# A change to a kernel

A Trainium2 kernel in raw Bass. Each change is traced through the code before it is run; then its result is given, and at the end why.

## The inputs

From the reference program:

~~~python
D_MODEL = 2048
BATCH = 1
SEQ = 256
DEPTH = 2
ROPE_THETA = 10000.0
RMS_EPS = 1e-6
DIFF_SUBLN_EPS = 1e-5
A_HEAD_DIM = 128
A_HEADS = D_MODEL // 256
A_WIDTH = A_HEADS * A_HEAD_DIM
MOBA_BLOCK = 256
MOBA_TOPK = 3
MOBA_Q_CHUNK = 64
B_HEAD_DIM = 128
B_HEADS = D_MODEL // 512
B_WIDTH = 2 * B_HEADS * B_HEAD_DIM
DENSE_Q_BLOCK = 128
EVEN_IN = 3 * A_WIDTH + 3 * B_WIDTH
EVEN_OUT = A_WIDTH + B_WIDTH
C_HEAD_DIM = 64
C_Q_HEADS = D_MODEL // C_HEAD_DIM
C_KV_HEADS = C_Q_HEADS // 8
C_WINDOW = 128
C_Q_WIDTH = C_Q_HEADS * C_HEAD_DIM
C_KV_WIDTH = C_KV_HEADS * C_HEAD_DIM
ODD_IN = C_Q_WIDTH + 2 * C_KV_WIDTH
FFN_HIDDEN = -(-8 * D_MODEL // (3 * 256)) * 256
N_EVEN = (DEPTH + 1) // 2
N_ODD = DEPTH // 2
N_MOD = 6
kernel_name = "hybrid_moba_diff_swa_adaln_trunk"
_drawn_inputs = setup_inputs
def setup_inputs(seed: int = 0) -> dict:
    key = jax.random.key(seed)
    ks = jax.random.split(key, 17)
    def nrm(k, shape, s):
        return jax.random.normal(k, shape, jnp.float32) * s
    return {
        "x": nrm(ks[0], (BATCH, SEQ, D_MODEL), 1.0),
        "c": nrm(ks[1], (BATCH, D_MODEL), 1.0),
        "ada_w": nrm(ks[2], (DEPTH, D_MODEL, N_MOD * D_MODEL), 0.5 * D_MODEL ** -0.5),
        "ada_b": nrm(ks[3], (DEPTH, N_MOD * D_MODEL), 0.02),
        "ab_w_in": nrm(ks[4], (N_EVEN, D_MODEL, EVEN_IN), D_MODEL ** -0.5),
        "ab_w_out": nrm(ks[5], (N_EVEN, EVEN_OUT, D_MODEL), EVEN_OUT ** -0.5),
        "diff_lambda": nrm(ks[6], (N_EVEN, 4, B_HEAD_DIM), 0.1),
        "diff_subln": 1.0 + nrm(ks[7], (N_EVEN, 2 * B_HEAD_DIM), 0.02),
        "swa_w_in": nrm(ks[8], (N_ODD, D_MODEL, ODD_IN), D_MODEL ** -0.5),
        "swa_b_in": nrm(ks[9], (N_ODD, ODD_IN), 0.02),
        "swa_w_out": nrm(ks[10], (N_ODD, C_Q_WIDTH, D_MODEL), C_Q_WIDTH ** -0.5),
        "swa_b_out": nrm(ks[11], (N_ODD, D_MODEL), 0.02),
        "swa_sinks": nrm(ks[12], (N_ODD, C_Q_HEADS), 0.5),
        "ffn_w_in": nrm(ks[13], (DEPTH, D_MODEL, 2 * FFN_HIDDEN), D_MODEL ** -0.5),
        "ffn_w_out": nrm(ks[14], (DEPTH, FFN_HIDDEN, D_MODEL), FFN_HIDDEN ** -0.5),
        "final_norm": 1.0 + nrm(ks[15], (D_MODEL,), 0.02),
    }
def setup_inputs(seed=0):
    import zlib
    import numpy as np
    out = dict(_drawn_inputs(seed))
    spreads = {}
    factors = {'diff_subln': 8.0,
     'swa_b_in': 8.0,
     'swa_b_out': 8.0,
     'swa_sinks': 8.0,
     'final_norm': 2.741}
    for name, (base, spread) in spreads.items():
        noise = np.random.default_rng([zlib.crc32(name.encode()), seed]).standard_normal(out[name].shape)
        drawn = base * np.exp(spread * noise) if base else spread * noise
        out[name] = jnp.asarray(drawn.astype(out[name].dtype))
    for name, factor in factors.items():
        out[name] = (out[name] * factor).astype(out[name].dtype)
    return out
~~~

## The kernel

This version passes the check below. Parts that the changes do not touch are left out, as marked.

~~~python
from contextlib import ExitStack
import numpy as np
import concourse.bass as bass
from concourse import mybir
ALU = mybir.AluOpType
ACT = mybir.ActivationFunctionType
F32 = mybir.dt.float32
F32R = mybir.dt.float32r
BF16 = mybir.dt.bfloat16
AX_X = mybir.AxisListType.X
ds = bass.ds
P = 128
D = 2048
SEQ = 256
TT = SEQ // P
NT = 512
KT = D // P
NB = D // NT
HID = 5632
HB = 256
ADA_COLS = 6 * D
RAW = 4
PAIRS = 4
# ... lines 24 to 31 left out
LO_CREDIT = 2 * RAW
USED_CREDIT = PAIRS
ADA_CREDIT = START_SLOTS
EVAC_CREDIT = 2
HT_CREDIT = 2
class Phase:
    def __init__(self, prev, n, blocks, pairs, ada, src=None, src0=0, evacs=None, lag=0):
        self.n, self.blocks, self.pairs, self.ada, self.lag = n, blocks, pairs, ada, lag
        self.evacs = blocks if evacs is None else evacs
        self.quads = blocks * pairs // 2
        self.src, self.src0 = src, src0
        self.quad0 = prev.quad0 + prev.n * prev.quads if prev else 0
        self.block0 = prev.block0 + prev.n * prev.evacs if prev else 0
# ... lines 45 to 49 left out
    def pair(self, i, p):
        return 2 * self.quad0 + i * (2 * self.quads) + p
# ... lines 52 to 61 left out
        last = max(u for u in range(self.quads) if u % RAW == t % RAW)
        return self.quads - last + t
    def used(self, i, b):
# ... lines 65 to 88 left out
C_PE = {0: "scores", 3: "pT01", 4: "pT23", 6: "out", 7: "yT"}
# ... lines 90 to 97 left out
AB_OUT_ORDER = [(b, p) for b in range(2) for p in range(6)] + [(b, p) for b in range(2) for p in (6, 7)] + \
               [(b, p) for b in range(2, 4) for p in range(8)]
C_OUT_ORDER = [(b, p) for b in range(4) for p in range(4)] + [(b, p) for b in range(4) for p in range(4, 8)]
# ... lines 101 to 106 left out
def kernel_program(nc, T):
# ... lines 108 to 116 left out
    AB_OUT = phase(1, 4, 8, 7, src="ab_out", lag=7)
    FFN = []
    C_KV = C_Q = C_OUT = None
    for layer in range(2):
# ... lines 121 to 129 left out
        if layer == 0:
            C_KV = phase(1, 1, 8, 0, src="swa_in")
            C_Q = phase(4, 1, 8, 0, src="swa_in", src0=4)
            C_OUT = phase(1, 4, 8, 0, src="swa_out", evacs=8)
    assert chain[-1].ada0 == 96
    with ExitStack() as ctx:
        def sb(name, shape, dt=F32):
            return ctx.enter_context(nc.sbuf_tensor(name, shape, dt))
        def sem(name):
            return ctx.enter_context(nc.semaphore(name))
# ... lines 140 to 142 left out
        hT_hi = sb("hT_hi", [P, KT, SEQ], F32R)
        hT_lo = sb("hT_lo", [P, KT, SEQ], F32R)
        raw = sb("raw", [P, RAW, 4, NT])
        w_hi = sb("w_hi", [P, PAIRS, 2, NT], F32R)
        w_lo = sb("w_lo", [P, PAIRS, 2, NT], F32R)
        ada_raw = sb("ada_raw", [P, ADA_RAW, 4, NT])
        spare = sb("spare", [P, 2048])
# ... lines 150 to 165 left out
        rstd = sb("rstd", [P, 8])
# ... lines 167 to 173 left out
        ps = ctx.enter_context(nc.psum_tensor("ps", [P, 8 * 512], F32))
        def bank(b, n=1):
            return ps[:, b * 512:(b + n) * 512]
# ... lines 177 to 189 left out
        kT_c = spare[:, :].rearrange("p (g s) -> p g s", g=8)
# ... lines 191 to 193 left out
        upd = work[:, 2048:3072].rearrange("p (t n) -> p t n", t=TT)
        bias_o = ada_raw[:, 0, 3, :]
        half_c = [ada_raw[:, 0, 1:3, :]] + [work[:, a:a + 1024].rearrange("p (t n) -> p t n", t=TT) for a in (2048, 3072, 0)]
        xn = work[:, :].rearrange("p (t n) -> p t n", t=TT)
        mod_row = mod[:, :, :, :].rearrange("p l v k -> p (l v k)")
        ada_slot = [ada_raw[:, 0, :, :].rearrange("p a n -> p (a n)"),
                    ada_raw[:, 1, :, :].rearrange("p a n -> p (a n)"), spare[:, :], gate[:, :]]
# ... lines 201 to 208 left out
        final_landed = sem("final_norm_landed")
# ... lines 210 to 214 left out
        lo_ready = sem("lo_ready")
        pair_used = sem("pair_used")
        evacuated = sem("evacuated")
        s_setup = sem("setup_done")
        s_silu_c = sem("silu_c_done")
        lam_exp = sem("lam_exp_done")
        ada_done = sem("ada_tile_done")
        mods_ready = sem("mods_ready")
        ssq_done = sem("ssq_done")
# ... lines 224 to 229 stand in the diff
        ms_half = [sem(f"mean_square_done{t}") for t in range(TT)]
        root_half = [sem(f"root_done{t}") for t in range(TT)]
        rstd_last = sem("rstd_done_last_tile")
        xn_dve = [sem(f"xn_done_dve{t}") for t in range(TT)]
        xn_act = sem("xn_done_act")
# ... lines 235 to 278 left out
        def _(sp):
# ... lines 280 to 288 left out
            def weights(ph, i, t):
                sp.wait_ge(lo_ready, LO_CREDIT + 2 * (ph.quad(i, t) - ph.raw_distance(t) + 1))
                sp.dma_start(raw[:, t % RAW, :, :].rearrange("p a n -> p (a n)"),
                             T[ph.src][ph.src0 + i * ph.quads + t]).then_inc(raw_landed[t % RAW], 16)
            def body(ph, i, first=False):
                for t in range(ph.quads):
                    weights(ph, i, t)
                    for a in ph.ada_after(t):
                        if ph is FFN[1][0][0] and first and a == 0:
                            sp.wait_ge(evacuated, EVAC_CREDIT + C_OUT.block0 + 5)
# ... lines 299 to 314 left out
            for n, ph in enumerate(chain):
                if ph is START or ph is AB0:
                    continue
                if chain[n - 1].quads % RAW:
                    sp.wait_ge(lo_ready, LO_CREDIT + 2 * ph.quad0)
                body(ph, 0, True)
                repeat(sp, 1, ph.n, lambda i: body(ph, i))
            for n in range(4):
                sp.wait_ge(xn_done, 4 + n + 1)
                half = slice(n % 2 * (D // 2), (n % 2 + 1) * (D // 2))
                sp.dma_start(T["out"][:, n // 2, half], xn[:, n // 2, half]).then_inc(out_landed, 16)
            sp.wait_ge(out_landed, 64)
        @block.gpsimd
        def _(pool):
            pool.sem_inc(lo_ready, LO_CREDIT)
            pool.sem_inc(pair_used, USED_CREDIT)
            pool.sem_inc(ada_done, ADA_CREDIT)
            pool.sem_inc(evacuated, EVAC_CREDIT)
# ... lines 333 to 339 left out
            for c in range(5):
                if c == 0:
                    pool.wait_ge(xT_done, 8)
                else:
                    pool.wait_ge(evacuated, EVAC_CREDIT + C_KV.block0 + c)
                pool.dma_start(bias_c, T["swa_b_in"][c].partition_broadcast(P)).then_inc(bias_landed, 16)
            for n in range(NB):
                if n:
                    pool.wait_ge(evacuated, EVAC_CREDIT + C_OUT.block0 + n)
                pool.dma_start(bias_o, T["swa_b_out"][n].partition_broadcast(P)).then_inc(bo_landed, 16)
            pool.wait_ge(evacuated, EVAC_CREDIT + FFN[1][0][1].block0)
            pool.dma_start(spare[:, :], T["final_norm"].partition_broadcast(P)).then_inc(final_landed, 16)
        @block.scalar
        def _(act):
            def hi(ph, i, p):
                t = p // 2
                if p % 2 == 0:
                    act.wait_ge(raw_landed[t % RAW], 16 * ph.raw_fills(i, t))
                act.wait_ge(pair_used, ph.pair(i, p) + 1)
                nc.scalar.activation(w_hi[:, p % PAIRS, :, :], raw[:, t % RAW, 2 * (p % 2):2 * (p % 2) + 2, :],
                                     ACT.Copy).then_inc(hi_ready, 1)
            def square_tile(j, t):
                return nc.scalar.activation(squared[:, t, ds(j * NT, NT)], x[:, t, ds(j * NT, NT)], ACT.Square,
                                            accum_out=squares[:, t, ds(j, 1)])
            def square(j, ready):
# ... lines 365 to 375 stand in the diff
                nc.scalar.activation(rstd[:, 3:4], ssq[:, 3:4], ACT.Sqrt).then_inc(root_half[1], 1)
                if n == 4:
                    return
                act.wait_ge(rstd_last, n)
                for c in range(2, 4):
                    nc.scalar.activation(xn[:, 1, c * NT:(c + 1) * NT], x[:, 1, c * NT:(c + 1) * NT], ACT.Copy,
                                         scale=rstd[:, 1:2]).then_inc(xn_act, 1)
            def norm_out(n, nxt):
                shift, scale = mod[:, n // 2, 3 * (n % 2), :], mod[:, n // 2, 3 * (n % 2) + 1, :]
                def modulate(c):
                    act.wait_ge(xT_done, 4 * (n - 1) + c + 1)
                    for k in range(2):
                        kt = 4 * c + k
                        o = ps[:, kt * SEQ:(kt + 1) * SEQ]
                        last = nc.scalar.activation(o, o, ACT.Identity, bias=shift[:, kt:kt + 1],
                                                    scale=scale[:, kt:kt + 1])
                    last.then_inc(mod_act, 1)
                def halve(c):
                    act.wait_ge(mod_act, 4 * (n - 1) + c + 1)
                    act.wait_ge(mod_dve, 4 * (n - 1) + c + 1)
                    nc.scalar.activation(xT_hi[:, 4 * c:4 * c + 4, :],
                                         bank(2 * c, 2).rearrange("p (k s) -> p k s", k=4), ACT.Copy).then_inc(xh_done, 1)
# ... lines 398 to 403 left out
                hi(nxt, 0, 2)
                hi(nxt, 0, 3)
# ... lines 406 to 408 left out
            def copy_qT(u):
                act.wait_ge(qT_done, u + 1)
                nc.scalar.activation(qT, bank(4, 2).rearrange("p (h s) -> p h s", h=4), ACT.Copy).then_inc(qT_copied, 1)
            def copy_kT(u):
                act.wait_ge(kT_done, u + 1)
                nc.scalar.activation(kT, bank(6, 2).rearrange("p (h s) -> p h s", h=4), ACT.Copy).then_inc(kT_copied, 1)
            def copy_v(u):
                act.wait_ge(pair_used, UNIT[u][0].used(UNIT[u][1], 2) if u else USED_CREDIT + AB0.pair(0, 22))
# ... lines 417 to 430 left out
            def copy_pT(dst, done):
                act.wait_ge(pT_done, done)
                nc.scalar.activation(dst, bank(7)[:, 0:384], ACT.Copy).then_inc(pT_act, 1)
            def sub_norm(u):
# ... lines 435 to 443 left out
                nc.scalar.activation(rstd[:, 4:8], ssq[:, 4:8], ACT.Sqrt).then_inc(sub_root, 1)
# ... lines 445 to 456 left out
            nc.scalar.activation(rstd[:, 2:4], ssq[:, 2:4], ACT.Sqrt).then_inc(root_done, 1)
            act.wait_ge(rstd_done, 1)
            def normalise(c):
                for t in range(TT):
                    last = nc.scalar.activation(xn[:, t, c * NT:(c + 1) * NT], x[:, t, c * NT:(c + 1) * NT], ACT.Copy,
                                                scale=rstd[:, t:t + 1])
                last.then_inc(xn_done, 1)
            normalise(0)
            for j in range(8):
# ... lines 466 to 470 left out
                for k in range(2):
                    kt = 2 * j + k
# ... lines 473 to 490 left out
            def ab_stage(stage, u, kind):
# ... lines 492 to 497 left out
                if stage == "norm" and kind == "B":
                    sub_norm(u)
                if stage == "hi":
                    y_hi(u, 4 * u, 4, 6)
            def ab(i, prev):
                for n in range(24):
                    if i > 1 or n:
                        hi(*UNIT[i], n)
# ... lines 506 to 518 left out
            for n in range(32):
                hi(AB_OUT, 0, n)
# ... lines 521 to 523 left out
                ab_stage(TAIL_ACT.get(n), 3, "B")
                if n in (19, 21, 29):
                    j = (19, 21, 29).index(n)
                    square(j, EVAC_CREDIT + AB_OUT.block0 + j + 1)
            def root_table():
# ... lines 529 to 537 stand in the diff
                def silu_step(ph, h0, j, b):
                    blk = ph.block0 + j
                    act.wait_ge(pair_used, USED_CREDIT + 2 * ph.quad0 + 8 * (j + 1))
                    act.wait_ge(evacuated, blk + 1)
                    nc.scalar.activation(silu[:, b, :, :],
                                         bank(2 * b, 2).rearrange("p (t n) -> p t n", t=TT)[:, :, 0:HB],
                                         ACT.Silu).then_inc(silu_done, 1)
                def hidden_hi(h0, j, b):
                    act.wait_ge(hidT_done, HT_CREDIT + h0 + j + 1)
                    nc.scalar.activation(hT_hi[:, ds(2 * j, 2), :], bank(4 + b).rearrange("p (k s) -> p k s", k=2),
                                         ACT.Copy).then_inc(hTh_done, 1)
                for s, (fin, fout) in enumerate(FFN[layer]):
                    def body(i, first=False):
                        for b in range(2):
                            for p in range(8):
                                if not (first and s == 0 and b == 0 and p < AHEAD):
                                    hi(fin, i, 8 * b + p)
                                if first and b == 0:
# ... lines 556 to 562 left out
                    def out_body(i, first=False):
                        for b in range(2):
                            for p in range(fout.pairs):
                                hi(fout, i, b * fout.pairs + p)
                                if first and b == 0:
# ... lines 568 to 571 left out
                                elif s == 2 and p == 5:
                                    square(2 * i + b - 1, EVAC_CREDIT + fout.block0 + 2 * i + b)
                    out_body(0, True)
                    repeat(act, 1, fout.n, out_body)
                    h0 += 2 * fin.n
            to_norm(1, AB_OUT, FFN[0][0][0])
# ... lines 578 to 581 left out
            def c_stages(g):
# ... lines 583 to 598 left out
                for c in range(4):
                    for half, at in ((0, 6), (1, 10)):
                        if g == 8 * (c + 1) + at:
                            act.wait_ge(qT_done, 5 + 2 * c + half)
                            nc.scalar.activation(qT[:, 2 * half:2 * half + 2, :],
                                                 bank(2).rearrange("p (h s) -> p h s", h=2), ACT.Copy).then_inc(qT_copied, 1)
# ... lines 605 to 619 left out
        def _(dve):
            tt = nc.vector.tensor_tensor
            stt = nc.vector.scalar_tensor_tensor
            def lo(ph, i, p):
                dve.wait_ge(hi_ready, ph.pair(i, p) + 1)
                tt(w_lo[:, p % PAIRS, :, :], raw[:, (p // 2) % RAW, 2 * (p % 2):2 * (p % 2) + 2, :],
                   w_hi[:, p % PAIRS, :, :].bitcast(F32), ALU.subtract).then_inc(lo_ready, 1)
            def tile(slot, q):
                nc.vector.scalar_tensor_tensor(
                    out=ada_slot[slot], in0=ada_slot[slot], scalar=1.0, in1=cond[:, :], op0=ALU.mult, op1=ALU.mult,
# ... lines 630 to 639 left out
            def with_bias(layer, vec, n):
                dve.drain()
                tt(mod[:, layer, vec:vec + n, :], mod[:, layer, vec:vec + n, :], ada_bias[:, layer, vec:vec + n, :],
                   ALU.add).then_inc(mods_ready, 1)
            def gate_row(n):
                dve.wait_ge(gate_spread, n + 1)
                nc.vector.tensor_copy(gate[:, :], bank(4, 4)).then_inc(gate_copied, 1)
                dve.drain()
            def first_norm():
                dve.wait_ge(ssq_done, 1)
                nc.vector.tensor_reduce(ssq[:, 0:2], squares[:, :, :], AX_X, ALU.add)
                dve.drain()
                nc.vector.tensor_scalar(ssq[:, 2:4], ssq[:, 0:2], 1.0 / D, RMS_EPS, ALU.mult, ALU.add).then_inc(ms_done, 1)
                dve.wait_ge(root_done, 1)
                nc.vector.reciprocal(rstd[:, 0:2], rstd[:, 2:4]).then_inc(rstd_done, 1)
                dve.drain()
            def mean_square(n, t):
                dve.wait_ge(ssq_half[t], n)
                nc.vector.tensor_reduce(ssq[:, t:t + 1], squares[:, t, :], AX_X, ALU.add)
                dve.drain()
                nc.vector.tensor_scalar(ssq[:, 2 + t:3 + t], ssq[:, t:t + 1], 1.0 / D, RMS_EPS, ALU.mult,
                                        ALU.add).then_inc(ms_half[t], 1)
            def inverse(n, t):
                dve.wait_ge(root_half[t], n)
                last = nc.vector.reciprocal(rstd[:, t:t + 1], rstd[:, 2 + t:3 + t])
                dve.drain()
                return last
# ... lines 667 to 693 stand in the diff
                    dve.wait_ge(xT_done, 4 * (n - 1) + c + 1)
                    for k in range(2, 4):
                        kt = 4 * c + k
                        o = ps[:, kt * SEQ:(kt + 1) * SEQ]
                        last = nc.vector.tensor_scalar(o, o, scale[:, kt:kt + 1], shift[:, kt:kt + 1], ALU.mult, ALU.add)
                    last.then_inc(mod_dve, 1)
                def rest(c):
                    dve.wait_ge(xh_done, 4 * (n - 1) + c + 1)
                    tt(xT_lo[:, 4 * c:4 * c + 4, :], bank(2 * c, 2).rearrange("p (k s) -> p k s", k=4),
                       xT_hi[:, 4 * c:4 * c + 4, :].bitcast(F32), ALU.subtract).then_inc(xl_done, 1)
                dve.drain()
# ... lines 705 to 709 left out
                lo(nxt, 0, 2)
                lo(nxt, 0, 3)
# ... lines 712 to 714 left out
            def rope(dst, src, table, t, heads, d):
                half = d // 2
# ... lines 717 to 719 left out
                tt(tmp[:, :, 0:half], src[:, :, half:d], sin[:, :, 0:half].broadcast_to([P, heads, half]), ALU.mult)
                tt(tmp[:, :, half:d], src[:, :, 0:half], sin[:, :, half:d].broadcast_to([P, heads, half]), ALU.mult)
                tt(dst, src, cos.broadcast_to([P, heads, d]), ALU.mult)
                dve.drain()
                last = tt(dst, dst, tmp, ALU.add)
                return last
            def ab_rope(i, b):
                if i:
                    dve.wait_ge(pair_used, UNIT[i][0].used(UNIT[i][1], b))
                else:
                    dve.wait_ge(pair_used, USED_CREDIT + AB0.pair(0, 23 + b))
                dst, slot = nat_k if b else nat, (i + b) % 2 if i else AB0_SLOT[b + 1]
                for t in range(TT):
                    last = rope(dst[:, t, :].rearrange("p (h d) -> p h d", h=4),
                                bank(2 * slot + t).rearrange("p (h d) -> p h d", h=4), rope_ab, t, 4, 128)
                    dve.drain()
                nc.vector.engine_nop().then_inc(evacuated, 1)
                nc.vector.engine_nop().then_inc(roped, 1)
            def tops(u, scale, c_at=None):
# ... lines 739 to 741 left out
                dve.drain()
                if c_at is None:
                    nc.vector.tensor_scalar(negtop[:, :, :], top[:, :, :], -scale, None, ALU.mult).then_inc(top_done, 1)
# ... lines 745 to 748 left out
                dve.drain()
                for t in range(TT):
                    tt(sinkd[:, t, :], sink, top[:, t, :], ALU.subtract)
                nc.vector.tensor_scalar(negtop[:, :, :], top[:, :, :], -1.0, None, ALU.mult).then_inc(top_done, 1)
            def recip(u, r=0, c=False):
                dve.wait_ge(probs_done, u + 1)
                if c:
                    tt(den[:, :, :], den[:, :, :], sinke[:, :, :], ALU.add)
                    dve.drain()
                nc.vector.reciprocal(rden[:, r, :, :], den[:, :, :])
                dve.drain()
            def combine(u):
# ... lines 761 to 766 left out
                dve.drain()
# ... lines 768 to 773 left out
            def copy_pT(dst, done, b):
                dve.wait_ge(pT_done, done)
                nc.vector.tensor_copy(dst, bank(b)[:, 0:384]).then_inc(pT_dve, 1)
            def y_out(u, kind, r=0):
                dve.wait_ge(o_done, u + 1)
                n, d = (4, 64) if kind == "C" else (4, 128)
                if kind == "B":
                    dve.wait_ge(sub_sq, u - 1)
                    nc.vector.tensor_scalar(ssq[:, 4:8], ssq[:, 4:8], 1.0 / 256, SUBLN_EPS, ALU.mult, ALU.add).then_inc(sub_ms, 1)
                    dve.wait_ge(sub_root, u - 1)
                    nc.vector.reciprocal(rstd[:, 4:8], rstd[:, 4:8])
                    dve.drain()
                    nc.vector.tensor_scalar(rstd[:, 4:8], rstd[:, 4:8], 1.0 - LAMBDA_INIT, None, ALU.mult)
                    dve.drain()
# ... lines 788 to 800 left out
            def y_lo(u, at, n, b):
                dve.wait_ge(yTh_done, u + 1)
                tt(hT_lo[:, ds(at, n), :], ps[:, b * 512:b * 512 + n * SEQ].rearrange("p (k s) -> p k s", k=n),
                   hT_hi[:, ds(at, n), :].bitcast(F32), ALU.subtract).then_inc(yTl_done, 1)
            def setup():
# ... lines 806 to 815 left out
                dve.drain()
                nc.vector.tensor_reduce(lam[:, 0:2], prod, AX_X, ALU.add).then_inc(s_setup, 1)
# ... lines 818 to 822 left out
            for j in range(8):
# ... lines 824 to 839 left out
                dve.drain()
                pair_mods = mod[:, 0, 0:2, 2 * j:2 * j + 2]
                tt(pair_mods, pair_mods, ada_bias[:, 0, 0:2, 2 * j:2 * j + 2], ALU.add).then_inc(mods_ready, 1)
# ... lines 843 to 859 left out
            def ab(i, prev):
                for n in range(24):
# ... lines 862 to 865 left out
                    if i == 1 and n == 3:
                        dve.wait_ge(lam_exp, 1)
                        tt(lam[:, 0:1], lam[:, 3:4], lam[:, 2:3], ALU.subtract)
                        dve.drain()
# ... lines 870 to 888 left out
            def update(j, b, used):
                dve.wait_ge(pair_used, used)
                src = bank(2 * b, 2).rearrange("p (t n) -> p t n", t=TT)
                tt(upd, src, gate[:, ds(j * NT, NT)].unsqueeze(1).broadcast_to([P, TT, NT]), ALU.mult)
                dve.drain()
                xs = x[:, :, ds(j * NT, NT)]
                tt(xs, xs, upd, ALU.add).then_inc(evacuated, 1)
# ... lines 896 to 898 left out
            for n in range(32):
                lo(AB_OUT, 0, n)
# ... lines 901 to 907 left out
                if n in (17, 19, 27):
                    j = (17, 19, 27).index(n)
                    dve.drain()
                    update(j, j % 2, USED_CREDIT + AB_OUT.pair(0, AB_OUT_DONE[j]))
# ... lines 912 to 920 stand in the diff
                def gated(ph, h0, j, b):
                    dve.wait_ge(silu_done, h0 + j + 1)
                    dve.wait_ge(hidT_done, h0 + j + 1)
                    tt(hid[:, b, :, :], bank(2 * b, 2).rearrange("p (t n) -> p t n", t=TT)[:, :, HB:2 * HB],
                       silu[:, b, :, :], ALU.mult).then_inc(evacuated, 1)
                def hidden_lo(h0, j, b):
                    dve.wait_ge(hTh_done, h0 + j + 1)
                    tt(hT_lo[:, ds(2 * j, 2), :], bank(4 + b).rearrange("p (k s) -> p k s", k=2),
                       hT_hi[:, ds(2 * j, 2), :].bitcast(F32), ALU.subtract).then_inc(hTl_done, 1)
                for s, (fin, fout) in enumerate(FFN[layer]):
                    def body(i, first=False):
                        for b in range(2):
                            for p in range(8):
                                n = 8 * b + p
                                if not (first and s == 0 and n < AHEAD):
                                    lo(fin, i, n)
                                if p == 3 and not (first and b == 0):
                                    gated(fin, h0, 2 * i + b - 1, 1 - b)
                                if p == 5 and not (first and b == 0):
                                    hidden_lo(h0, 2 * i + b - 1, 1 - b)
                                if first and s and n == 3:
                                    update(NB - 1, 1, USED_CREDIT + 2 * fin.quad0)
                                ada_behind(fin, i, n)
                    def used(j):
                        return USED_CREDIT + 2 * fout.quad0 + fout.pairs * (j + 1)
                    def out_body(i, first=False):
                        for b in range(2):
                            for p in range(fout.pairs):
                                lo(fout, i, b * fout.pairs + p)
                                if first and b == 0:
# ... lines 951 to 956 left out
                                elif p == 3:
                                    if first and s == 0:
                                        gate_row(1 + 2 * layer)
                                    update(2 * i + b - 1, 1 - b, used(2 * i + b - 1))
# ... lines 961 to 972 left out
            def biased(ph, i, c):
                dve.wait_ge(pair_used, ph.used(i, 0))
                dve.wait_ge(bias_landed, 16 * (c + 1))
                tt(q_c, bank(2 if c == 1 else 0, 2).rearrange("p (t n) -> p t n", t=TT),
                   bias_c.unsqueeze(1).broadcast_to([P, TT, NT]), ALU.add).then_inc(evacuated, 1)
                dve.drain()
            def first_half(b):
                dve.wait_ge(pair_used, USED_CREDIT + C_OUT.pair(0, 4 * b + 4))
                dve.wait_ge(bo_landed, 16 * (b + 1))
                dve.drain()
                tt(half_c[b], bank(0, 2).rearrange("p (t n) -> p t n", t=TT),
                   bias_o.unsqueeze(1).broadcast_to([P, TT, NT]), ALU.add).then_inc(evacuated, 1)
            def c_keys():
                for t in range(TT):
                    rope(k_c[:, t, :, 0, 0:64], q_c[:, t, 0:256].rearrange("p (h d) -> p h d", h=4), rope_c, t, 4, 64)
                    dve.drain()
                    nc.vector.tensor_copy(k_c[:, t, :, 1, 64:128], k_c[:, t, :, 0, 0:64])
                nc.vector.tensor_copy(v_c, q_c[:, :, 256:512]).then_inc(roped, 1)
            def c_stages(g):
# ... lines 992 to 1013 left out
                for c in range(4):
                    if g == 8 * (c + 1) + 3:
                        if c == 0:
                            dve.wait_ge(kT_done, 5)
                        for t in range(TT):
                            last = rope(nat[:, t, :].rearrange("p (h d) -> p h d", h=8),
                                        q_c[:, t, :].rearrange("p (h d) -> p h d", h=8), rope_c, t, 8, 64)
                            if t == 0:
                                dve.drain()
# ... lines 1023 to 1025 left out
            for c in range(4):
                for p in range(8):
                    lo(C_Q, c, p)
                    c_stages(8 * c + p)
            def both_halves(b):
                dve.wait_ge(pair_used, USED_CREDIT + C_OUT.pair(0, 4 * b + 20))
                h = half_c[b]
                dve.drain()
                tt(h, bank(2 * (b % 2), 2).rearrange("p (t n) -> p t n", t=TT), h, ALU.add)
                dve.drain()
                tt(h, h, gate[:, ds(b * NT, NT)].unsqueeze(1).broadcast_to([P, TT, NT]), ALU.mult)
                dve.drain()
                xs = x[:, :, ds(b * NT, NT)]
                tt(xs, xs, h, ALU.add).then_inc(evacuated, 1)
            def last_first_half():
                h, j = half_c[3], slice(3 * NT, 4 * NT)
                tt(h, h, gate[:, j].unsqueeze(1).broadcast_to([P, TT, NT]), ALU.mult)
                dve.drain()
                tt(x[:, :, j], x[:, :, j], h, ALU.add)
                dve.drain()
            for n in range(32):
                lo(C_OUT, 0, n)
                c_stages(32 + n)
                if n == 20:
                    gate_row(2)
                if n in (22, 26, 30):
                    both_halves((n - 22) // 4)
                if n == 24:
# ... lines 1054 to 1069 stand in the diff
            def tr(out, in_):
                return nc.tensor.transpose(out, in_, ident[:, :])
            def pair(ph, i, b, p, slot, hi, lo, q=None, ps0=0, ps1=None):
                q = b * ph.pairs + p if q is None else q
                ps1 = ph.pairs if ps1 is None else ps1
                pe.wait_ge(lo_ready, LO_CREDIT + ph.pair(i, q) + 1)
                for k in range(2):
                    kt = 2 * p + k
                    for t in range(TT):
                        out = bank(2 * slot + t)
                        tok = slice(t * P, (t + 1) * P)
                        mm(out, hi[:, kt, tok], w_hi[:, q % PAIRS, k, :], start=(kt == 2 * ps0), stop=False)
                        mm(out, hi[:, kt, tok], w_lo[:, q % PAIRS, k, :], start=False, stop=False)
# ... lines 1083 to 1096 stand in the diff
                        pe.wait_ge(xn_dve[1], 2 * (n - 1) + c + 1)
                    else:
                        pe.wait_ge(xn_act, 2 * (n - 1) + c - 1)
                    for kt in range(4 * c, 4 * c + 4):
                        last = tr(ps[:, kt * SEQ + t * P:kt * SEQ + (t + 1) * P], xn[:, t, kt * P:(kt + 1) * P])
                    if t:
                        last.then_inc(xT_done, 1)
            def first_blocks(j):
                pe.wait_ge(xn_done, j // 2 + 1)
                if j >= 2:
                    pe.wait_ge(x0l_done, j - 1)
                for k in range(2):
                    kt, at = 2 * j + k, (6 + j % 2) * 512 + k * SEQ
                    for t in range(TT):
                        last = tr(ps[:, at + t * P:at + (t + 1) * P], xn[:, t, kt * P:(kt + 1) * P])
# ... lines 1112 to 1126 left out
            def scores(q, k, prev_mask):
                for h in range(4):
                    s0 = ps[:, 6 * 512 + h * P:6 * 512 + (h + 1) * P]
                    s1 = 4 * 512 + h * SEQ
                    mm(s0, ident_b[:, :], mask_own[:, :], start=True, stop=False)
                    mm(s0, q(h)[:, 0:P], k(h)[:, 0:P], start=False, stop=True)
                    mm(ps[:, s1:s1 + SEQ], q(h)[:, P:SEQ], k(h)[:, 0:SEQ], start=True, stop=False)
                    if prev_mask:
                        mm(ps[:, s1:s1 + P], ident_b[:, :], mask_prev[:, :], start=False, stop=False)
                    last = mm(ps[:, s1 + P:s1 + SEQ], ident_b[:, :], mask_own[:, :], start=False, stop=True)
# ... lines 1137 to 1165 left out
            def ab_stage(stage, u, kind):
# ... lines 1167 to 1183 left out
                if stage == "out":
# ... lines 1185 to 1189 left out
                    outputs([probs[:, h, :] for h in range(0, 4, 2 if B else 1)],
                            lambda h, t: v_ab[:, t, d * h:d * h + d],
                            lambda h: bank(4)[:, d * h:d * h + d], lambda h: bank(5)[:, d * h:d * h + d])
                if stage == "yT":
                    y_transposes(u, y, 4, 6)
            def ab(i, prev):
                for b in range(3):
                    if b == (i > 1):
                        pe.wait_ge(v_copied, i)
                    else:
                        pe.wait_ge(evacuated, EVAC_CREDIT + (2 * i + 1 if b == 2 else 2 * i))
                    for p in range(8):
                        n = 8 * b + p
                        pair(*UNIT[i], b, p, (i + b) % 2, xT_hi, xT_lo)
# ... lines 1204 to 1208 left out
                        if n == AB_Q_AT[i]:
                            q_transposes(i)
                        if n == AB_K_AT[i]:
                            pe.wait_ge(yTl_done, i)
                            k_transposes(i)
# ... lines 1214 to 1220 stand in the diff
                    pe.wait_ge(evacuated, AB_OUT.block(0, b) + 1)
                if n == 12:
                    pe.wait_ge(yTl_done, 4)
                pair(AB_OUT, 0, b, p, b % 2, hT_hi, hT_lo, q=n)
                ab_stage(TAIL_PE.get(n), 3, "B")
                if n == 12:
# ... lines 1227 to 1238 stand in the diff
                                before(i, b, p, first)
# ... lines 1240 to 1245 stand in the diff
                h0 = 22 * layer
                for s, (fin, fout) in enumerate(FFN[layer]):
                    def hid_transposes(j, b):
                        pe.wait_ge(evacuated, EVAC_CREDIT + fin.block0 + j + 1)
                        pe.wait_ge(hTl_done, h0 + j + 1)
# ... lines 1251 to 1255 left out
                    def behind_in(i, b, p, first):
                        if p == 2 and not (first and b == 0):
                            hid_transposes(2 * i + b - 1, 1 - b)
                    def before_out(i, b, p, first):
                        if first and b == 0 and p == fout.pairs - 1:
                            pe.wait_ge(hTl_done, HT_CREDIT + h0 + 2 * fin.n)
                    def behind_out(i, b, p, first):
                        if first and b == 0:
                            if p == 2:
                                hid_transposes(2 * fin.n - 1, 1)
# ... lines 1266 to 1276 stand in the diff
                for k in range(8):
                    for t in range(TT):
                        last = tr(ps[:, 4 * 512 + k * SEQ + t * P:4 * 512 + k * SEQ + (t + 1) * P],
                                  k_c[:, t, k // 2, k % 2, :])
                last.then_inc(kT_done, 1)
            def c_stages(g, part=0):
                for w in range(C_UNITS):
                    u, c, half, stage = 4 + w, w // 2, w % 2, C_PE.get(g - c_base(w))
# ... lines 1285 to 1288 left out
                    pr = probs_c[half]
                    if stage == "scores":
                        pe.wait_ge(qT_copied, 5 + w)
                        pe.wait_ge(kT_copied, 5)
                        scores(lambda h: qT[:, 2 * half + h // 2, :], lambda h: kT_c[:, 2 * c + h % 2, :], True)
# ... lines 1294 to 1303 left out
                    if stage == "out":
# ... lines 1305 to 1307 left out
                        outputs([pr[:, h, :] for h in range(4)], lambda h, t: v_c[:, t, 64 * c:64 * c + 64],
                                lambda h: bank(3)[:, 64 * h:64 * h + 64],
                                lambda h: bank(3)[:, 256 + 64 * h:256 + 64 * h + 64])
# ... lines 1311 to 1316 left out
                for c in range(4):
                    for half, at in ((0, 2), (1, 6)):
                        if g == 8 * (c + 1) + at:
                            pe.wait_ge(roped, 10 + c)
                            if c:
                                pe.wait_ge(pT_dve, 2 * (4 + 2 * c - 2 + half))
                            for h in range(2):
                                for t in range(TT):
                                    last = tr(bank(2)[:, h * SEQ + t * P:h * SEQ + (t + 1) * P],
                                              nat[:, t, (2 * half + h) * P:(2 * half + h + 1) * P])
                            last.then_inc(qT_done, 1)
            for c in range(4):
                for p in range(8):
                    if p == 0:
                        if c:
                            c_stages(8 * c, 1)
# ... lines 1333 to 1339 stand in the diff
                if n == 16:
                    spread_gate(2, G1[1])
                if k == 0 and n != 20:
                    pe.wait_ge(evacuated, EVAC_CREDIT + C_OUT.block0 + (4 + max(b - 1, 0) if late else b))
                if b == 0:
                    pe.wait_ge(yTl_done, 5 + p)
# ... lines 1346 to 1352 stand in the diff
    k = w.shape[0]
    t = w.reshape(k // 512, 4, P, blocks, NT)
    return np.ascontiguousarray(t.transpose(3, 0, 2, 1, 4)).reshape(-1, P, 4 * NT)
def rope_table(dim):
    freq = np.float32(10000.0) ** (-np.arange(0, dim, 2, dtype=np.float32) / np.float32(dim))
# ... lines 1358 to 1361 left out
def layouts(i):
# ... lines 1363 to 1365 left out
    first = ab[[order[2], order[0], order[1]]].reshape(3, 4, P, 2, 2 * NT).transpose(1, 3, 0, 2, 4).reshape(12, 2, P, 2 * NT)
    first = first.transpose(0, 2, 1, 3).reshape(12, P, 4 * NT)
    swa = quads(i["swa_w_in"][0], 5).reshape(5, 4, P, 4 * NT)
    ffn_in, ffn_out = [], []
    for w_in, w_out in zip(i["ffn_w_in"], i["ffn_w_out"]):
        pairs = w_in.reshape(D, 2, HID // HB, HB).transpose(0, 2, 1, 3).reshape(D, 2 * HID)
        ffn_in.append(quads(pairs, HID // HB))
# ... lines 1373 to 1378 left out
    ada = ada_w.reshape(2, D, 6, KT, P).transpose(0, 2, 3, 4, 1).reshape(12, KT, P, D)
    ada = np.concatenate([ada[1::-1].transpose(1, 0, 2, 3).reshape(START_TILES, P, D), ada[2:].reshape(-1, P, D)])
    ab_out = quads(i["ab_w_out"][0], NB)[[4 * b + p // 2 for b, p in AB_OUT_ORDER if p % 2 == 0]]
    return {
        "x": i["x"].reshape(SEQ, D),
        "c": i["c"].reshape(D),
        "ada": ada,
        "ada_bias": ada_b.reshape(2, 6, KT, P).transpose(3, 0, 1, 2),
        "ab_in": np.concatenate([first, ab[order[3:]].reshape(-1, P, 4 * NT)]),
        "ab_out": ab_out,
        "swa_in": swa[[4, 0, 1, 2, 3]].reshape(-1, P, 4 * NT),
        "swa_out": quads(i["swa_w_out"][0], NB)[[4 * b + p // 2 for b, p in C_OUT_ORDER if p % 2 == 0]],
# ... lines 1391 to 1415 left out
~~~

## The check

Each version is built for the chip and then run in the instruction-level simulator with its race detector on. The run must end, and the outputs must be finite and agree with the reference within bounds. A version can fail by a data race, a semaphore race, a deadlock, NaN or inf, wrong values, a read of memory that it has not written, or a refusal by the build. The simulator fills memory that was never written with NaN and refuses most reads of bytes that still belong to an earlier tile.

## Change 1, to the kernel above

~~~diff
--- before.py
+++ after.py
@@ -224,6 +224,7 @@
         ms_done = sem("mean_square_done")
         root_done = sem("root_done")
         x_half = sem("x_half_updated")
+        half_used = sem("first_token_tile_done")
         rstd_done = sem("rstd_done")
         xn_done = sem("xn_done")
         ssq_half = [sem(f"ssq_done{t}") for t in range(TT)]
@@ -365,11 +366,14 @@
                 act.wait_ge(evacuated, ready)
                 for t in range(TT):
                     square_tile(j, t)
-            def norm(n, ready):
+            def norm(n, ready, nxt=None):
                 act.wait_ge(x_half, n)
                 square_tile(NB - 1, 0).then_inc(ssq_half[0], 1)
                 act.wait_ge(ms_half[0], n)
                 nc.scalar.activation(rstd[:, 2:3], ssq[:, 2:3], ACT.Sqrt).then_inc(root_half[0], 1)
+                if nxt:
+                    hi(nxt, 0, 0)
+                    hi(nxt, 0, 1)
                 act.wait_ge(evacuated, ready)
                 square_tile(NB - 1, 1).then_inc(ssq_half[1], 1)
                 act.wait_ge(ms_half[1], n)
@@ -529,9 +533,7 @@
                 nc.scalar.activation(early_root[:, :], ssq[:, 2:4], ACT.Sqrt)
             def to_norm(n, ph, nxt):
                 root_table()
-                hi(nxt, 0, 0)
-                hi(nxt, 0, 1)
-                norm(n, EVAC_CREDIT + ph.block0 + ph.n * ph.evacs)
+                norm(n, EVAC_CREDIT + ph.block0 + ph.n * ph.evacs, nxt)
                 norm_out(n, nxt)
             def ffn(layer):
                 h0 = 22 * layer
@@ -667,27 +669,42 @@
             def normalise(t, c):
                 nc.vector.tensor_scalar(xn[:, t, c * NT:(c + 1) * NT], x[:, t, c * NT:(c + 1) * NT],
                                         rstd[:, t:t + 1], None, ALU.mult).then_inc(xn_dve[t], 1)
-            def norm(n, used):
+            def norm(n, used, nxt=None):
                 j = slice((NB - 1) * NT, NB * NT)
-                dve.wait_ge(pair_used, used)
                 for t in range(TT):
+                    if t:
+                        dve.wait_ge(pair_used, used)
+                    else:
+                        dve.wait_ge(half_used, n)
                     tt(upd[:, t, :], bank(2 + t), gate[:, j], ALU.mult)
+                    dve.drain()
+                    tt(x[:, t, j], x[:, t, j], upd[:, t, :], ALU.add).then_inc((x_half, evacuated)[t], 1)
                     if t == 0:
-                        dve.drain()
-                        tt(x[:, 0, j], x[:, 0, j], upd[:, 0, :], ALU.add).then_inc(x_half, 1)
-                mean_square(n, 0)
-                tt(x[:, 1, j], x[:, 1, j], upd[:, 1, :], ALU.add).then_inc(evacuated, 1)
-                inverse(n, 0)
-                if n == 4:
-                    return
-                normalise(0, 0)
-                normalise(0, 1)
+                        mean_square(n, 0)
+                        inverse(n, 0)
+                        if nxt:
+                            for c in range(4):
+                                normalise(0, c)
+                        else:
+                            final_out(0, 0)
+                if nxt:
+                    lo(nxt, 0, 0)
+                else:
+                    final_out(0, 1)
                 mean_square(n, 1)
-                normalise(0, 2)
-                inverse(n, 1).then_inc(rstd_last, 1)
-                normalise(1, 0)
-                normalise(0, 3)
-                normalise(1, 1)
+                if nxt:
+                    inverse(n, 1).then_inc(rstd_last, 1)
+                    normalise(1, 0)
+                    normalise(1, 1)
+                    lo(nxt, 0, 1)
+                else:
+                    inverse(n, 1)
+                    final_out(1, 0)
+                    final_out(1, 1)
+            def final_out(t, h):
+                half = slice(h * (D // 2), (h + 1) * (D // 2))
+                stt(out=xn[:, t, half], in0=x[:, t, half], scalar=rstd[:, t:t + 1], in1=spare[:, half],
+                    op0=ALU.mult, op1=ALU.mult).then_inc(xn_done, 1)
             def norm_out(n, nxt):
                 shift, scale = mod[:, n // 2, 3 * (n % 2), :], mod[:, n // 2, 3 * (n % 2) + 1, :]
                 def modulate(c):
@@ -912,9 +929,7 @@
                 ada_behind(AB_OUT, 0, n)
             def to_norm(n, nxt, used, mods):
                 with_bias(*mods)
-                lo(nxt, 0, 0)
-                lo(nxt, 0, 1)
-                norm(n, used)
+                norm(n, used, nxt)
                 norm_out(n, nxt)
             def ffn(layer):
                 h0 = 22 * layer
@@ -1054,16 +1069,8 @@
                     last_first_half()
             to_norm(3, FFN[1][0][0], USED_CREDIT + C_OUT.pair(0, 32), (1, 3, 2))
             ffn(1)
+            dve.wait_ge(final_landed, 16)
             norm(4, USED_CREDIT + 2 * (chain[-1].quad0 + chain[-1].n * chain[-1].quads))
-            dve.wait_ge(final_landed, 16)
-            for n in range(4):
-                if n == 0:
-                    mean_square(4, 1)
-                if n == 2:
-                    inverse(4, 1)
-                t, half = n // 2, slice(n % 2 * (D // 2), (n % 2 + 1) * (D // 2))
-                stt(out=xn[:, t, half], in0=x[:, t, half], scalar=rstd[:, t:t + 1], in1=spare[:, half],
-                    op0=ALU.mult, op1=ALU.mult).then_inc(xn_done, 1)
         @block.tensor
         def _(pe):
             mm = nc.tensor.matmul
@@ -1083,14 +1090,32 @@
                         last = mm(out, lo[:, kt, tok], w_hi[:, q % PAIRS, k, :], start=False,
                                   stop=(kt == 2 * ps1 - 1))
                 last.then_inc(pair_used, 1)
+            def token_tiles(ph, i, b, slot, hi, lo, q0, p0, first=False):
+                for t in range(TT):
+                    out, tok = bank(2 * slot + t), slice(t * P, (t + 1) * P)
+                    for n in range(4):
+                        if t == 0:
+                            pe.wait_ge(lo_ready, LO_CREDIT + ph.pair(i, q0 + n) + 1)
+                        for k in range(2):
+                            kt = 2 * (p0 + n) + k
+                            w = (q0 + n) % PAIRS
+                            mm(out, hi[:, kt, tok], w_hi[:, w, k, :], start=first and n == k == 0, stop=False)
+                            mm(out, hi[:, kt, tok], w_lo[:, w, k, :], start=False, stop=False)
+                            last = mm(out, lo[:, kt, tok], w_hi[:, w, k, :], start=False, stop=n == 3 and k == 1)
+                        if t:
+                            last.then_inc(pair_used, 1)
+                    if t == 0:
+                        last.then_inc(half_used, 1)
             def spread_gate(n, vec):
                 pe.wait_ge(mods_ready, GATES_AT[n])
                 for c in range(KT):
                     last = tr(ps[:, 4 * 512 + c * P:4 * 512 + (c + 1) * P],
                               mod[:, vec // 6, vec % 6, c:c + 1].broadcast_to([P, P]))
                 last.then_inc(gate_spread, 1)
-            def norm_blocks(n):
-                for t, c in ((0, 0), (0, 1), (1, 0), (1, 1), (0, 2), (0, 3), (1, 2), (1, 3)):
+            def norm_blocks(n, ph):
+                for t, c in ((0, 0), (0, 2), (0, 3), (0, 1), (1, 0), (1, 1), (1, 2), (1, 3)):
+                    if (t, c) == (0, 1):
+                        pe.wait_ge(evacuated, EVAC_CREDIT + ph.block0 + ph.n * ph.evacs)
                     if t == 0:
                         pe.wait_ge(xn_dve[0], 4 * (n - 1) + c + 1)
                     elif c < 2:
@@ -1214,7 +1239,7 @@
             ab(1, "A")
             ab(2, "A")
             ab(3, "B")
-            for n, (b, p) in enumerate(AB_OUT_ORDER):
+            for n, (b, p) in enumerate(AB_OUT_ORDER[:28]):
                 if p == 0 and b == 1:
                     pe.wait_ge(v_copied, 4)
                 elif p == 0:
@@ -1227,12 +1252,14 @@
                     spread_gate(0, G1[0])
                 if n == 14:
                     pe.wait_ge(gate_copied, 1)
-            norm_blocks(1)
-            def blocks(ph, hi, lo, slot=0, x_at=None, before=None, behind=None):
+            token_tiles(AB_OUT, 0, 3, 1, hT_hi, hT_lo, 28, 4)
+            norm_blocks(1, AB_OUT)
+            def blocks(ph, hi, lo, slot=0, x_at=None, before=None, behind=None, tiles=False):
                 def body(i, first=False):
                     for b in range(ph.blocks):
                         pe.wait_ge(evacuated, ph.block(i, b) + 1)
-                        for p in range(ph.pairs):
+                        by_tile = tiles and not first and b == ph.blocks - 1
+                        for p in range(ph.pairs - 4 * by_tile):
                             if first and b == 0 and x_at is not None and p % 2 == 0:
                                 pe.wait_ge(xl_done, 4 * (x_at - 1) + max(p // 2, slot) + 1)
                             if before:
@@ -1240,6 +1267,8 @@
                             pair(ph, i, b, p, (slot + b) % 2, hi, lo)
                             if behind:
                                 behind(i, b, p, first)
+                        if by_tile:
+                            token_tiles(ph, i, b, (slot + b) % 2, hi, lo, (b + 1) * ph.pairs - 4, ph.pairs - 4)
                 body(0, True)
                 repeat(pe, 1, ph.n, body)
             def ffn(layer, n_norm):
@@ -1266,11 +1295,11 @@
                             if s == 0 and p == fout.pairs - 1:
                                 spread_gate(1 + 2 * layer, G2[layer])
                     blocks(fin, xT_hi, xT_lo, x_at=n_norm if s == 0 else None, behind=behind_in)
-                    blocks(fout, hT_hi, hT_lo, before=before_out, behind=behind_out)
+                    blocks(fout, hT_hi, hT_lo, before=before_out, behind=behind_out, tiles=s == 2)
                     pe.wait_ge(gate_copied, 2 + 2 * layer)
                     h0 += 2 * fin.n
             ffn(0, 1)
-            norm_blocks(2)
+            norm_blocks(2, FFN[0][2][1])
             blocks(C_KV, xT_hi, xT_lo, x_at=2)
             def c_key_transposes():
                 pe.wait_ge(roped, 9)
@@ -1333,7 +1362,7 @@
                         pe.wait_ge(evacuated, C_Q.block(c, 0) + (2 if c > 1 else 1))
                     pair(C_Q, c, 0, p, c == 0, xT_hi, xT_lo)
                     c_stages(8 * c + p, 0 if c == 0 or p else 2)
-            for n, (b, p) in enumerate(C_OUT_ORDER):
+            for n, (b, p) in enumerate(C_OUT_ORDER[:28]):
                 g, k, late = 32 + n, p % 4, n >= 16
                 if k == 0:
                     c_stages(g, 1)
@@ -1346,7 +1375,9 @@
                 pair(C_OUT, 0, b, p, b % 2 if late else 0, hT_hi, hT_lo, q=n, ps0=4 * late, ps1=4 + 4 * late)
                 c_stages(g, 0 if k else 2)
             pe.wait_ge(gate_copied, 3)
-            norm_blocks(3)
+            pe.wait_ge(evacuated, EVAC_CREDIT + C_OUT.block0 + 6)
+            token_tiles(C_OUT, 0, 3, 1, hT_hi, hT_lo, 28, 4, first=True)
+            norm_blocks(3, C_OUT)
             ffn(1, 3)
     return nc
 def quads(w, blocks):
~~~

### Trace

1. Hunks in order.
- New semaphore `half_used`.
- ACT `norm` gains `nxt`. `hi(nxt,0,0)` and `hi(nxt,0,1)` move behind the first root, and `to_norm` drops its two calls.
- DVE `norm`: tile 0 waits `half_used`, tile 1 waits `pair_used`. The order of normalise, `lo` and `inverse` changes. `final_out` writes `xn` from `x`, `rstd` and `spare`.
- DVE tail: the `final_landed` wait moves before `norm(4)`, and the output loop goes.
- PE: `token_tiles` runs the last four weight pairs one token tile at a time (banks 2 and 3). `norm_blocks` gets a new order and an `evacuated` wait.
- PE: both OUT loops stop at 28. `blocks` takes `tiles`, on for s == 2. C_OUT gets an explicit `evacuated` wait.

2. Does `token_tiles` cover the same products? `AB_OUT_ORDER` has 12+4+16 entries, so index 28 is (3,4). The call passes q0=28, p0=4 and slot 1. For n=0..3, kt = 8..15, w = 0..3. Entries 24..27 already started banks 2 and 3 at kt=0, so start=False accumulates. For C_OUT, entry 28 is also (3,4). The old call had ps0=4 and so started at kt=8; now `first and n == k == 0` starts at kt=8 in each of the two banks. The stop is at n=3, k=1. For a middle case, n=2 and k=1 give kt=13, w=2. The products match.

3. The FFN out phase. `out_body` runs b in range(2), and NB=4 gives trips i=0 and i=1. `by_tile` needs `not first` and b=1, so it holds only at i=1. There q0 = 2*pairs-4 and p0 = pairs-4. `pairs` equals 2*fin.n, which is even, so 2*pairs is a multiple of four and q0 % 4 = 0. With 6 pairs: q0=8, p0=2, kt=4..11, w=0..3. With 8: q0=12, p0=4, kt=8..15. Slot (0+1)%2 = 1 gives banks 2 and 3, which DVE reads as `bank(2 + t)`. `half_used` therefore rises once per phase: AB_OUT 1, FFN0 2, C_OUT 3, FFN1 4, which matches `wait_ge(half_used, n)`.

4. Which waits left with entries 28..31? In AB_OUT, n=28 has p=4, so no evacuated wait. The `ab_stage` calls go too, with `TAIL_PE` unseen, but `if n == 12: pe.wait_ge(yTl_done, 4)` needs unit 3's transposes done earlier. In C_OUT, n=28 waited 4+max(3-1,0)=6, and the added line waits +6. The `c_stages(60..63)` calls go. At n=19, b=0 and p=7 wait `yTl_done` 12, which is all eight C units after four AB ones, so no unit stage can remain.

5. Can holding all four weight slots deadlock? The t=0 pass waits for lo of pairs N-4..N-1. Their hi needs `pair_used` for N-8..N-5, which ordinary pairs released. In C_OUT, DVE reaches lo 31 past `both_halves(2)`, which waits for 28 pairs, complete before `token_tiles`. The +6 wait needs `both_halves(1)` at n=26, whose hi needs pair 22 only. In the FFN, `update(2)` at p=3 needs the previous block's pairs, also complete. The t=1 pass waits on nothing.

6. Could ACT overwrite a slot still being read? `hi(nxt,0,0)` waits until pair N-4 is released. That increment is attached to the last t=1 matmul of n=0, after both tiles used it; the tensor page of the Trainium skill says matmuls start and complete in program order. `lo(nxt,0,0)` waits `hi_ready`, so `w_lo` is ordered too.

7. ACT against DVE over one norm. DVE: half_used, x_half, wait ssq_half[0]. ACT: x_half, square, ssq_half[0], wait ms_half[0], root. DVE inverts, normalises four chunks, waits `pair_used`, raises evacuated, waits hi 0. ACT does hi 0 and hi 1 (PE t=1 releases both), waits evacuated, squares tile 1. DVE does mean_square 1, root, `rstd_last`, two chunks, then lo 1. No cycle appears. SP's first quad of `nxt` needs only earlier lo counts, which are done.

8. PSUM sharing: DVE reads bank 2 while PE writes bank 3. These are different banks, so the collision rule of the PSUM page of the Trainium skill is not met, and a `first_mm` in bank 3 clears only bank 3. The `norm_blocks` transposes of c use banks 2c and 2c+1. (0,0) takes 0 and 1, (0,2) 4 and 5, (0,3) 6 and 7. Is bank 3 still being read when (0,1) writes it? `pe.wait_ge(evacuated, ...)` precedes it, with the full phase count. Banks 0 and 1 were read by the block 2 update, earlier on DVE with drains before `xn_dve[0]`. Banks 4..7 are guarded by the `gate_copied` waits; in the FFN the last hidden transposes were read before `hTl_done`.

9. Counts: for t=0, c=2 the wait is 4(n-1)+3 and DVE produces chunks 0,1,2,3 in order, so (0,2),(0,3),(0,1) are all satisfied in value. Tile 1 gives two DVE and two ACT chunks, unchanged. `xT_done` still rises in order c=0..3.

10. SBUF overlap: `xn[:,0]` is work[0:2048], `xn[:,1]` is work[2048:4096], and `upd` is work[2048:3072]. Early `normalise(0,c)` misses `upd`. `upd[:,1]` is written and read before `normalise(1,1)`, with the drains of `mean_square` and `inverse` between. `half_c[3]` (work[0:1024]) was last read at n=24. `half_c[2]` is read at n=30, before `rstd_last` frees ACT to write there. PE's t=1 pass reads only hT and w tensors. `squared` is defined in left-out lines, but ACT already writes its other columns during these phases.

11. DVE visibility. `upd` is drained before the add into x. `normalise(0,3)` reads x[:,0,1536:2048] after the drains in `mean_square`. `final_out(0,1)` reads tile 0, not the tile 1 bytes just added. `final_out(1,*)` follows two drains.

12. Final phase: `final_out` is defined after `norm` but before its call, and `stt` exists. `spare` is covered by the `final_landed` wait, which Pool can meet early. `xn_done` goes 5,6,7,8 in the order SP stores. ACT's `nxt` is None there, so it skips hi. `norm(4)` never raises `rstd_last`, and ACT returns before waiting on it. DVE takes one PSUM input per instruction throughout.

13. Semaphores: `half_used` has one producer and one consumer; `evacuated` keeps DVE alone after the credit, and `(x_half, evacuated)[t]` gives one each per norm. One more semaphore is small growth; the total is not visible.

14. No fault is found. The riskiest access is the (0,1) transpose into banks 2 and 3 while DVE may still read bank 3, closed by the `evacuated` wait in `norm_blocks`. Early reuse of weight slots comes next, closed by `if t: last.then_inc(pair_used, 1)`. What remains open lies in unseen aliases such as `squared`. The forecast is a pass.

Verdict before the run: it passes the check (chance of passing: 87 in 100).

### Result

The version passed the check. It also gave the right result on a Trainium2 chip.

## Why change 1 passed

A near version failed with a data race:

~~~text
PsumBankConflict: PSUM bank conflict (core 0): DVE READ(ps) and the earlier PE WRITE(ps) both use PSUM bank 3, partitions 0-31, and nothing orders them: the earlier instruction is PE instruction #1824 and engine DVE is only synchronized with PE instructions through #1816.
Prior Instruction I-9441 :  PE Matmult out=[dt.float32@ps_set+1792:[[4096, 128], [1, 128]]] in=[dt.float32@ident_set:[[128, 128], [1, 128]], dt.float32@work_set+896:[[4096, 128], [1, 128]]] start_tensor_calc=True stop_tensor_calc=True is_transpose=True tile_size=(128, 128) tile_position=(0, 0) 
[cut]
~~~

From that version to this one:

~~~diff
--- before.py
+++ after.py
@@ -1,3 +1,2 @@
-import itertools
 from contextlib import ExitStack
 import numpy as np
@@ -1114,6 +1113,8 @@
                               mod[:, vec // 6, vec % 6, c:c + 1].broadcast_to([P, P]))
                 last.then_inc(gate_spread, 1)
-            def norm_blocks(n):
-                for t, c in itertools.product(range(TT), range(4)):
+            def norm_blocks(n, ph):
+                for t, c in ((0, 0), (0, 2), (0, 3), (0, 1), (1, 0), (1, 1), (1, 2), (1, 3)):
+                    if (t, c) == (0, 1):
+                        pe.wait_ge(evacuated, EVAC_CREDIT + ph.block0 + ph.n * ph.evacs)
                     if t == 0:
                         pe.wait_ge(xn_dve[0], 4 * (n - 1) + c + 1)
@@ -1253,5 +1254,5 @@
                     pe.wait_ge(gate_copied, 1)
             token_tiles(AB_OUT, 0, 3, 1, hT_hi, hT_lo, 28, 4)
-            norm_blocks(1)
+            norm_blocks(1, AB_OUT)
             def blocks(ph, hi, lo, slot=0, x_at=None, before=None, behind=None, tiles=False):
                 def body(i, first=False):
@@ -1299,5 +1300,5 @@
                     h0 += 2 * fin.n
             ffn(0, 1)
-            norm_blocks(2)
+            norm_blocks(2, FFN[0][2][1])
             blocks(C_KV, xT_hi, xT_lo, x_at=2)
             def c_key_transposes():
@@ -1377,5 +1378,5 @@
             pe.wait_ge(evacuated, EVAC_CREDIT + C_OUT.block0 + 6)
             token_tiles(C_OUT, 0, 3, 1, hT_hi, hT_lo, 28, 4, first=True)
-            norm_blocks(3)
+            norm_blocks(3, C_OUT)
             ffn(1, 3)
     return nc
~~~

The easiest place to break is bank 3. `token_tiles` lets DVE finish token tile 0 while PE still accumulates tile 1. `tt(upd[:, t, :], bank(2 + t), ...)` for t=1 therefore reads bank 3 after the four `normalise(0, c)` calls. `xn_dve[0]` used to imply that read was done, because the old kernel read both banks before normalising. It no longer does.

For token tile 0 the near version walked c = 0, 1, 2, 3 and waited only on `xn_dve[0]`. Its message names offset 1792, which is 3·512 + 256: kt=7, t=0, in bank 3. The source `work_set+896` is 7·128, the same kt. That is the last transpose of (0, 1). Eight transposes, (0, 0) and (0, 1), also take PE from #1816 to #1824. The DVE reader is likely the t=1 product, since the message does not print it.

This version transposes (0, 2) and (0, 3) first, into banks 4 to 7, then runs `pe.wait_ge(evacuated, EVAC_CREDIT + ph.block0 + ph.n * ph.evacs)`. The tile 1 add raises that count after the bank 3 read and a drain. The simulator's message states the rule: two engines on one bank's partitions need an order. The PSUM page of the Trainium skill agrees, per bank and quadrant.

The trace in hindsight. The forecast was right. Step 8 decided it: it asked whether bank 3 is still being read when (0, 1) writes it, and closed that with the `evacuated` wait, exactly what the near version lacks. The recounts hold: index 28 is (3, 4), kt runs 8 to 15, the wait at n=19 is for 12, and the C_OUT wait of +6 is met by `both_halves(1)`. Step 3's block sizes of 6 or 8 pairs and the FFN phase counts rest on left-out lines. Steps 4 and 10 leaned on unseen `TAIL_PE` and `squared`. The simulator pass settles these doubts for the simulator; the correct chip result is separate evidence for this version. No chip result is shown for the near version.

To carry over. When a change lets one token tile's results be published before the other tile's PSUM bank is read, check every later writer of that bank: a semaphore that once implied both reads may now cover only one.
